# A change to a kernel

A Trainium2 kernel in raw Bass. Each change is traced through the code before it is run; then its result is given, and at the end why.

## The inputs

From the reference program:

~~~python
D_MODEL = 1024
BATCH = 1
SEQ = 512
DEPTH = 2
GRID_W = 64
CTX_LEN = 256
N_MIXERS = 2
N_SSD_LAYERS = (DEPTH + N_MIXERS - 1) // N_MIXERS
N_ATTN_LAYERS = DEPTH // N_MIXERS
EPS = 1e-6
SSD_EXPAND = 2
D_INNER = SSD_EXPAND * D_MODEL
SSD_HEADDIM = 64
SSD_HEADS = D_INNER // SSD_HEADDIM
SSD_GROUPS = 8
SSD_HPG = SSD_HEADS // SSD_GROUPS
D_STATE = 128
CONV_W = 5
SSD_CHUNK = 128
CONV_DIM = D_INNER + 2 * SSD_GROUPS * D_STATE
SSD_IN_DIM = 2 * D_INNER + 2 * SSD_GROUPS * D_STATE + 2 * SSD_HEADS
HEAD_DIM = 64
N_Q_HEADS = D_MODEL // HEAD_DIM
N_KV_HEADS = 4
Q_PER_KV = N_Q_HEADS // N_KV_HEADS
D_ATTN = N_Q_HEADS * HEAD_DIM
QKV_DIM = (N_Q_HEADS + 2 * N_KV_HEADS) * HEAD_DIM
ROPE_AXIS_DIM = HEAD_DIM // 2
ROPE_THETA = 10000.0
Q_BLOCK = 128
N_EXPERTS = 16
D_EXPERT = D_MODEL
EC_CAPACITY = 2
DEPTH_2 = 1
CHUNK = 64
N_MEM = 256
BRANCH_WIDTH = 512
N_BRANCH = 3
LRU_WIDTH = BRANCH_WIDTH
LRU_BLOCKS = 8
LRU_BLOCK = LRU_WIDTH // LRU_BLOCKS
CONV_WIDTH = 4
LRU_C = 8.0
def setup_inputs(seed=0):
    out = dict(first_inputs(seed))
    for name, value in second_inputs(seed + 1).items():
        if name != "x":
            out[name + "_2"] = value
    return out
def setup_inputs(seed=0):
    import zlib
    import numpy as np
    out = dict(_drawn_inputs(seed))
    spreads = {}
    factors = {'attn_q_norm_w': 8.0,
     'attn_k_norm_w': 8.0,
     'lru_b_a_2': 22.642,
     'lru_b_x_2': 8.0,
     'pool_scale_2': 4.909,
     'b_gate_2': 8.0,
     'g_mix_post_2': 3.454,
     'g_mem_pre_2': 4.44,
     'g_mem_kv_2': 2.959,
     'g_mem_post_2': 13.894,
     'g_ffn_pre_2': 11.422,
     'g_ffn_post_2': 22.021}
    for name, (base, spread) in spreads.items():
        noise = np.random.default_rng([zlib.crc32(name.encode()), seed]).standard_normal(out[name].shape)
        drawn = base * np.exp(spread * noise) if base else spread * noise
        out[name] = __import__('jax').numpy.asarray(drawn.astype(out[name].dtype))
    for name, factor in factors.items():
        out[name] = (out[name] * factor).astype(out[name].dtype)
    return out
~~~

## The kernel

This version passes the check below. Parts that the changes do not touch are left out, as marked.

~~~python
import itertools
from contextlib import ExitStack
import numpy as np
import concourse.bass as bass
from concourse import mybir
F32 = mybir.dt.float32
F32R = mybir.dt.float32r
BF16 = mybir.dt.bfloat16
ALU = mybir.AluOpType
ACT = mybir.ActivationFunctionType
AX = mybir.AxisListType
P = 128
D = 1024
KD = D // P
LAT, CTX = 512, 256
NL, NC = LAT // P, CTX // P
# ... lines 17 to 20 left out
DI = 2048
H = 32
# ... lines 23 to 30 left out
E = 16
# ... lines 32 to 39 left out
AREA = 34848
# ... lines 41 to 66 left out
        first, before = len(self.ends), self.marks
# ... lines 68 to 72 left out
        before, blocks_before, out = self.marks, self.blocks_p, []
# ... lines 74 to 86 left out
        k, ks, cols, _ = blocks[m]
# ... lines 88 to 96 left out
        k, ks, cols, _ = blocks[m]
# ... lines 98 to 154 left out
class Stage:
    def __init__(self, env, base):
        self.env = env
        self.at = base
    def __enter__(self):
        self.es = ExitStack()
        self.bank = self.env.sem_banks[self.env.stage % 2]
# ... lines 162 to 165 left out
    def sb(self, name, shape):
        size = int(np.prod(shape[1:]))
        self.at += size
        assert self.at <= AREA, (name, self.at)
        return carve(self.env, self.at - size, shape)
# ... lines 171 to 174 left out
    def sem(self, name):
        num = self.bank[self.n]
        self.n += 1
        return self.es.enter_context(self.env.nc.semaphore(f"{name}_{self.env.stage}", num))
# ... lines 179 to 196 left out
def carve_r(env, name, at, shape, dtype=F32R):
# ... lines 198 to 213 left out
def setup(env):
    nc, ins = env.nc, env.ins
    with Stage(env, 0) as st:
# ... lines 217 to 233 left out
        ps = env.ps
# ... lines 235 to 241 left out
        def _(pool):
            pool.memset(rows[:], 0.0).then_inc(masks, 1)
            pool.memset(env.ones[:], 1.0)
            pool.memset(env.ident[:], 0.0)
# ... lines 246 to 248 left out
            pool.affine_select(out=env.ident[:], in_=env.ident[:], compare_op=ALU.not_equal, fill=1.0,
# ... lines 250 to 257 left out
            pool.tensor_copy(env.ident_b[:], env.ident[:])
# ... lines 259 to 266 left out
        def _(pe):
            pe.wait_ge(masks, 2)
            pe.wait_ge(loaded, 16 * (len(pieces) + 1))
            for t in range(tiles):
                pe.transpose(ps[:, t, 0:P], rows[:, t, :], env.ident[:]).then_inc(turned, 1)
# ... lines 272 to 287 left out
def col(env, name, i=0):
    a = env.col_at[name] + i
    return env.cols[:, a:a + 1]
class Modulate:
    def __init__(self, env, st, chunks, banks, keep=()):
        self.env, self.chunks, self.banks, self.keep = env, chunks, banks, keep
# ... lines 294 to 311 left out
    def prepare(self, pool):
        pool.memset(self.cond, 0.0)
        pool.tensor_copy(self.pick, self.env.ident[:, 0:2])
        pool.drain()
        pool.tensor_copy(self.cond[:, :, 0:2], self.env.cond[:])
        for j in range(1, 4):
            pool.tensor_tensor(self.pick, self.pick, self.env.ident[:, 32 * j:32 * j + 2], ALU.add)
            pool.drain()
        pool.drain().then_inc(self.ready, 1)
    def products(self, pe, i, k):
        env, bank = self.env, self.banks[0]
# ... lines 323 to 328 left out
        for q in range(KD):
            j = 32 * (q % 4)
            mm = pe.matmul(env.ps[j:j + 32, bank, :], self.cond[:, q, :], w[:, q, :], start=q < 4, stop=q >= 4,
                           skip_group_check=True)
# ... lines 333 to 338 left out
    def sums(self, pe, i):
# ... lines 340 to 349 left out
    def turn(self, pe, i):
        pe.wait_ge(self.added, i + 1)
        for j in range(4):
            a = i * HALF + j * P
            tr = pe.transpose(self.env.ps[:, self.banks[1], 2 * j:2 * j + 2], self.rows[:, a:a + P], self.env.ident[0:2, 0:2])
        tr.then_inc(self.turned, 1)
    def file(self, dve, i):
        env, (layer, c) = self.env, self.chunks[i]
# ... lines 358 to 375 left out
def prologue(env, base, hT):
    ps, ring = env.ps, env.ring_
# ... lines 378 to 380 left out
    with Stage(env, base) as st:
# ... lines 382 to 384 left out
        ss, rstd = st.sb("mean_square", [P, NT]), st.sb("rstd", [P, NT])
# ... lines 386 to 401 left out
        def _(pe):
            def turn(n):
                o, m, u, k = groups[n]
                if n >= 4:
                    pe.wait_ge(out, n - 3)
                pe.wait_ge(scaled, (o + m) // P)
                for j in range(o // P, (o + m) // P):
                    a = j * P - o
                    tr = pe.transpose(ps[:, n % 4, a:a + P], x[:, j, k * P:(k + 1) * P], env.ident[:])
                tr.then_inc(turned, 1)
            for i in range(2):
                mod.products(pe, i, at[i])
                mod.sums(pe, i)
                mod.turn(pe, i)
            for n in range(4):
                turn(n)
            mod.products(pe, 2, at[2])
            for n in range(4, 6):
                turn(n)
            mod.sums(pe, 2)
            for n in range(6, 8):
                turn(n)
            mod.turn(pe, 2)
            mod.products(pe, 3, at[3])
            mod.sums(pe, 3)
            mod.turn(pe, 3)
            for n in range(8, len(groups)):
                turn(n)
        @block.scalar
        def _(act):
# ... lines 432 to 436 left out
            act.activation(rstd, ss, ACT.Sqrt).then_inc(rooted, 1)
# ... lines 438 to 440 left out
            for i in range(NT):
                act.activation(x[:, i, :], x[:, i, :], ACT.Copy, scale=rstd[:, i:i + 1]).then_inc(scaled, 1)
# ... lines 443 to 453 left out
        def _(dve):
# ... lines 455 to 457 left out
            dve.reciprocal(rstd, rstd).then_inc(inverse, 1)
# ... lines 459 to 474 left out
        mm = pe.matmul(out, a, b, start=start and n == 0, stop=stop and n == 2)
    return mm
def norm_turn(env, base, src, hT, groups, width=D, token_out=None, load=None, keep=None, ssd=False, ahead=()):
    parts = isinstance(hT, tuple)
    ps, ring = env.ps, env.ring_
    nt = sum(g[1] for g in groups)
    kd = width // P
    with Stage(env, base) as st:
# ... lines 483 to 489 left out
        rstd = st.sb("rstd", [P, nt])
# ... lines 491 to 495 left out
        whole = st.sb("features", [P, 2, HALF]) if parts else None
# ... lines 497 to 531 left out
        def _(act):
            for i in range(nt + 2):
# ... lines 534 to 541 left out
                if 1 <= i <= nt:
                    act.wait_ge(eps_in, i)
                    act.activation(rstd[:, i - 1:i], ss[:, i - 1:i], ACT.Sqrt).then_inc(rooted, 1)
                if ssd and i >= 2:
                    act.wait_ge(inverse, i - 1)
                    act.activation(xn[:, i - 2, :], src[:, t0 + i - 2, :], ACT.Copy, scale=rstd[:, i - 2:i - 1]).then_inc(scaled, 1)
            n = 0
            for gi, (_, m, sc, sh) in enumerate(groups):
                for k in range(kd):
                    if parts and not sh:
# ... lines 552 to 554 left out
                    elif parts:
# ... lines 556 to 567 left out
        def _(dve):
            for i in range(nt + 2):
# ... lines 570 to 579 left out
                if i >= 2:
                    dve.wait_ge(rooted, i - 1)
                    dve.reciprocal(rstd[:, i - 2:i - 1], rstd[:, i - 2:i - 1]).then_inc(inverse, 1)
                    if not ssd:
                        dve.drain()
                        dve.tensor_scalar(xn[:, i - 2, :], src[:, t0 + i - 2, :], rstd[:, i - 2:i - 1], None, ALU.mult).then_inc(scaled, 1)
            n = 0
            for gi, (_, m, sc, sh) in enumerate(groups):
                for k in range(kd):
                    if parts:
# ... lines 590 to 610 left out
        def _(pe):
            n = 0
            for first, m, _, _ in groups:
                pe.wait_ge(scaled, first - t0 + m)
                for k in range(kd):
# ... lines 616 to 619 left out
                    for j in range(m):
                        tr = pe.transpose(ps[:, n % 8, j * P:(j + 1) * P], xn[:, first - t0 + j, k * P:(k + 1) * P],
                                          env.ident[:])
# ... lines 623 to 640 left out
def ssd_project(env, t, base):
    ps, ring, ins = env.ps, env.ring_, env.ins
    nz, nx = DI // HALF, (DI + 2 * G * NS) // HALF
    ft = nx * 4
    with Stage(env, base) as st:
        tm = st.sb("token_major", [P, 2, TOK])
        zb = st.sb("silu_z", [P, 2, HALF])
        pad = st.sb("padded", [P, 2, PADW])
# ... lines 649 to 666 left out
        parts = [[(all_k, slice(0, 2 * H), 2)]] + [marked(HALF)] * nz + [[(all_k, slice(f * P, (f + 1) * P), 2) for f in range(4)]] * nx
        m0, b0, blocks = ring.marks, ring.blocks_p, []
        for n, chunk in enumerate(parts):
# ... lines 670 to 709 left out
        def _(pe):
# ... lines 711 to 717 left out
            for n in range(nz):
                for b in range(4):
# ... lines 720 to 722 left out
                    for i in range(NT):
# ... lines 724 to 726 left out
                        elif b == 0 and i == 4:
                            pe.wait_ge(out, 2)
                            for j in range(NT):
                                tr = pe.transpose(ps[:, 5, j * 2 * H:(j + 1) * 2 * H], sx[0:2 * H, 0, j * P:(j + 1) * P],
                                                  env.ident[0:2 * H, 0:2 * H])
# ... lines 732 to 743 left out
                    elif b == 2:
                        mod.sums(pe, n)
                    elif b == 3:
                        mod.turn(pe, n)
            g = g0
            def turn(f):
                pe.wait_ge(silu, f + 1)
                if f >= 1:
                    pe.wait_ge(filed, f)
                b = 4
                src = sx[:, f % 2, :]
                for i in range(NT):
                    tr = pe.transpose(ps[:, b + i // 4, (i % 4) * P:(i % 4 + 1) * P], src[:, i * P:(i + 1) * P], env.ident[:])
                tr.then_inc(turned, 1)
            for f in range(ft):
# ... lines 759 to 771 left out
                if 1 <= f <= 24:
                    turn(f - 1)
                n = nz + f // 4
                if n < mod.n:
                    if f % 4 == 1:
                        mod.products(pe, n, at[n])
                    elif f % 4 == 2:
                        mod.sums(pe, n)
                    elif f % 4 == 3:
                        mod.turn(pe, n)
# ... lines 782 to 872 left out
def ssd_scan(env, t, base):
    ps = env.ps
# ... lines 875 to 893 left out
    with Stage(env, base) as st:
# ... lines 895 to 905 left out
        ex = env.parts[:, 0, 0:6 * W4].rearrange("p (b d w) -> p b d w", b=3, d=2)
# ... lines 907 to 915 left out
        sums, sums_e, sums_v = st.sem("sums"), st.sem("sums_exp"), st.sem("sums_neg")
# ... lines 917 to 946 left out
        def _(pe):
            af = flat(t.a[:])
            for b, lhs in enumerate((env.tri[:, 0, :], env.tri[:, 1, :], env.tri[:, 2, :], env.tri[:, 3, :], env.ones[:])):
                mm = pe.matmul(ps[:, b, 0:NT * 2 * H], lhs, af, start=True, stop=True)
            mm.then_inc(sums, 1)
# ... lines 952 to 959 left out
            def front(u):
# ... lines 961 to 963 left out
                for d in range(2):
                    if 2 * u + d >= 3:
                        pe.wait_ge(exp_s, 2 * u + d - 2)
                    pe.matmul(spread_at(u, d), env.ident_b[:], env.mask_b[:, d:d + 1, :].broadcast_to([P, HPG, P]),
                              start=True, stop=False, skip_group_check=True)
                    k = d * G + g
                    pe.matmul(spread_at(u, d), sel[:, k:k + 1].broadcast_to([P, P]), acB[:, c, :], start=False, stop=True,
                              skip_group_check=True).then_inc(bc_s, 1)
# ... lines 972 to 1012 left out
        def _(act):
            act.activation(lndt, t.dt[:], ACT.Ln)
            act.wait_ge(sums, 1)
# ... lines 1016 to 1102 left out
        def _(dve):
            dve.tensor_reduce(blocks_, env.ident[:].rearrange("p (j h) -> p h j", h=HPG), AX.X, ALU.add)
            dve.tensor_reduce(picks, env.ident[:, 0:2 * H].rearrange("p (g h) -> p g h", h=HPG), AX.X, ALU.add)
            dve.drain()
            dve.tensor_reduce(y1[:, 0:2 * G], env.ident[:, 2 * H:P].rearrange("p (g h) -> p g h", h=HPG), AX.X, ALU.add)
# ... lines 1108 to 1159 left out
def project_add(env, base, X, hT, kd, gate=None, norm=None, load=None, out=None, ahead=None):
    ps, ring = env.ps, env.ring_
    nk = -(-kd // KD)
    with Stage(env, base) as st:
        spread = st.sb("row_weights", [P, D])
# ... lines 1165 to 1181 left out
        def _(sp):
            sp.dma_start(spread, (norm if gate is None else gate).partition_broadcast(P)).then_inc(row_in, 16)
# ... lines 1184 to 1206 left out
        def _(act):
# ... lines 1208 to 1215 left out
            if gate is None:
                act.activation(junk[:, 0:1], env.ones[:, 0:1], ACT.Sqrt)
# ... lines 1218 to 1231 left out
        def _(dve):
# ... lines 1233 to 1235 left out
            if gate is not None:
                for n in range(2):
                    h = slice(n * HALF, (n + 1) * HALF)
                    for j in range(NL):
                        dve.wait_ge(ring.done, closed(n, j))
                        dve.tensor_tensor(o[:, j % 2, h], ps[:, 4 * n + j, :], spread[:, h], ALU.mult)
# ... lines 1242 to 1247 left out
            def weigh(n, j):
                h = slice(n * HALF, (n + 1) * HALF)
                dve.wait_ge(squared, n * NL + j + 1)
                dve.tensor_tensor(o[:, j, h], ps[:, 4 * n + j, :], spread[:, h], ALU.mult)
# ... lines 1252 to 1264 left out
def gate_turn(env, base, y, rstd, parts):
    ps, ring = env.ps, env.ring_
    order = list(reversed(range(NT)))
    with Stage(env, base) as st:
# ... lines 1269 to 1274 left out
        bank = lambda p, b: ps[:, 4 * (p % 2) + b, :]
# ... lines 1276 to 1283 left out
        def _(dve):
            def lows(p):
                for b in range(4):
                    dve.wait_ge(high, 4 * p + b + 1)
                    hi, lo = (quad(x, b) for x in parts[order[p]])
                    dve.tensor_tensor(lo, bank(p, b), hi, ALU.subtract).then_inc(low, 1)
# ... lines 1290 to 1296 left out
            dve.tensor_scalar(rstd, rstd, EPS, None, ALU.add).then_inc(eps_in, 1)
            dve.wait_ge(rooted, 1)
            dve.reciprocal(rstd, rstd)
        @block.scalar
        def _(act):
            for p, i in enumerate(order):
                act.wait_ge(gated, p + 1)
                act.drain()
                act.activation(zb[:, p % 2, :], y[:, i, :], ACT.Square, scale=float(DI) ** -0.5,
                               accum_out=rstd[:, i:i + 1]).then_inc(squared, 1)
                for b in range(4):
                    act.wait_ge(turned, 4 * p + b + 1)
                    act.activation(quad(parts[i][0], b), bank(p, b), ACT.Copy).then_inc(high, 1)
            act.wait_ge(eps_in, 1)
            act.activation(rstd, rstd, ACT.Sqrt).then_inc(rooted, 1)
        @block.tensor
        def _(pe):
            for p, i in enumerate(order):
                pe.wait_ge(gated, p + 1)
                for b in range(4):
                    if p >= 2:
                        pe.wait_ge(low, 4 * (p - 2) + b + 1)
                    for k in range(4):
                        a = (4 * b + k) * P
                        tr = pe.transpose(bank(p, b)[:, k * P:(k + 1) * P], y[:, i, a:a + P], env.ident[:])
                    tr.then_inc(turned, 1)
def ssd_out(env, base, X, rstd, parts, gates, load):
    ps, ring = env.ps, env.ring_
    kd, pairs = 2 * KD, KD
    per = pairs - 1 + NT
    with Stage(env, base) as st:
# ... lines 1328 to 1345 left out
        def _(pe):
            for m, (_, ks, cols, _) in enumerate(cuts):
# ... lines 1348 to 1350 left out
                for i in range(NT):
                    if n == 1 and q == 0:
                        pe.wait_ge(out, i + 1)
                    for k in (2 * q, 2 * q + 1):
                        mm = products(pe, ps[:, i, :], tuple(x[:, k, :] for x in parts[i]), (hi[:, k % 2, :], lo[:, k % 2, :]),
# ... lines 1356 to 1370 left out
        def _(dve):
# ... lines 1372 to 1379 left out
            def leave(n):
                h = slice(n * HALF, (n + 1) * HALF)
                for i in range(NT):
                    dve.wait_ge(ring.done, m0 + n * per + pairs + i)
                    dve.scalar_tensor_tensor(o[:, i % 2, :], ps[:, i, :], rstd[:, i:i + 1], rows[:, int(i >= NL), h],
                                             ALU.mult, ALU.mult).then_inc(out, 1)
                    dve.drain()
                    dve.tensor_tensor(X[:, i, h], X[:, i, h], o[:, i % 2, :], ALU.add)
            for m in range(pairs + CUTS - 1):
                low(m)
            dve.wait_ge(rows_in, 16 * len(gates))
            dve.wait_ge(x_in, 16 * len(load))
            leave(0)
            for m in range(pairs + CUTS - 1, 2 * pairs):
                low(m)
            leave(1)
def dispatch(env, layer, X, nt, start, top):
    ps = env.ps
    segs = [(0, NL)] + ([(NL, NC)] if nt > NL else [])
    rows = 16 if nt == NL else 48
    rounds = PICK[0] // 8
    with Stage(env, nt * D) as st:
        xT = st.sb("features", [P, KD, nt * P])
# ... lines 1403 to 1409 stand in the diff
        mx, sm = st.sb("row_max", [P, nt]), st.sb("row_sum", [P, nt])
        aff = st.sb("affinities", [P, NL, rows])
        left = [st.sb(f"left_to_pick{i}", [rows, LAT]) for i in range(2)]
        val = st.sb("picked_values", [rows, PICK[0]])
        twice = [st.sb(f"{n}_twice", [rows, 2, m]) for m in PICK for n in ("index", "value")]
        at_u = st.sb("picked_index", [rows, PICK[0]]).bitcast(mybir.dt.uint32)
        assert st.at <= top
        w_in, squared, eps_in, rooted = st.sem("router_in"), st.sem("squared"), st.sem("eps_in"), st.sem("rooted")
        inverse, stored, kept = st.sem("rstd_ready"), st.sem("rows_stored"), st.sem("sum_kept")
        scaled = st.sem("rows_scaled")
# ... lines 1420 to 1427 stand in the diff
            sp.dma_start(env.sum_dram[layer][0:nt * P, :].rearrange("(t p) d -> p t d", p=P), X[:, 0:nt, :]).then_inc(kept, 16)
            start(sp)
            sp.wait_ge(stored, 16 * nt)
# ... lines 1431 to 1436 stand in the diff
            def turn(i):
                for h in range(2):
                    b = 2 * (i % 3) + h
                    if i >= 3:
                        pe.wait_ge((out_a, out_v)[h], i - 2)
                    for k in range(4):
# ... lines 1443 to 1466 stand in the diff
                tr = pe.transpose(ps[0:rows, 0, i * P:(i + 1) * P], aff[:, i, :], env.ident[:])
            tr.then_inc(by_expert, 1)
            pe.wait_ge(picked, 1)
            for q, x in enumerate(twice[0:2 * len(segs)]):
                tr = pe.transpose(ps[0:2 * PICK[q // 2], 1, 64 * q:64 * q + rows], x.rearrange("p n s -> p (n s)"),
                                  env.ident[0:rows, 0:rows])
            tr.then_inc(by_slot, 1)
        @block.scalar
        def _(act):
            for i in range(nt):
                act.wait_ge(turned, 2 * i + 1)
                act.activation(xT[:, 0:4, i * P:(i + 1) * P], ps[:, 2 * (i % 3), :].rearrange("p (k t) -> p k t", k=4),
                               ACT.Copy).then_inc(out_a, 1)
                act.drain()
                act.activation(junk, X[:, i, :], ACT.Square, scale=float(D) ** -0.5, accum_out=ss[:, i:i + 1]).then_inc(squared, 1)
            act.wait_ge(eps_in, 1)
            act.activation(rstd, ss, ACT.Sqrt).then_inc(rooted, 1)
            act.wait_ge(centred, 1)
            act.activation(lg, lg, ACT.Exp).then_inc(exped, 1)
            act.wait_ge(turned, 2 * nt)
            act.wait_ge(kept, 16)
            for i in range(nt):
                act.activation(X[:, i, :], X[:, i, :], ACT.Copy, scale=rstd[:, i:i + 1]).then_inc(scaled, 1)
                act.wait_ge(scaled, i + 1)
                act.dma_start(env.xn_dram[layer][i * P:(i + 1) * P, :], X[:, i, :]).then_inc(stored, 16)
        @block.vector
        def _(dve):
            def out(i):
                dve.wait_ge(turned, 2 * i + 2)
                dve.tensor_copy(xT[:, 4:8, i * P:(i + 1) * P],
# ... lines 1497 to 1509 stand in the diff
            n = len(segs)
            dve.tensor_copy(shift[:, 0:n, :], ps[:, 7, 0:n * E].rearrange("p (u e) -> p u e", e=E))
            dve.wait_ge(rooted, 1)
            dve.reciprocal(rstd, rstd).then_inc(inverse, 1)
# ... lines 1514 to 1520 stand in the diff
            dve.drain()
            dve.tensor_reduce(mx, lg, AX.X, ALU.max)
            dve.drain()
            dve.tensor_tensor(lg, lg, spread(mx), ALU.subtract).then_inc(centred, 1)
            dve.wait_ge(exped, 1)
            dve.tensor_reduce(sm, lg, AX.X, ALU.add)
            dve.drain()
            dve.reciprocal(mx, sm)
            dve.drain()
            dve.wait_ge(cleared, 1)
            for u, (o, m) in enumerate(segs):
                last = dve.tensor_tensor(aff[:, 0:m, 32 * u:32 * u + E], lg[:, o:o + m, :],
                                         mx[:, o:o + m].unsqueeze(2).broadcast_to([P, m, E]), ALU.mult)
            dve.drain().then_inc(aff_s, 1)
            dve.wait_ge(by_expert, 1)
            a, b = left
            dve.tensor_copy(a, ps[0:rows, 0, :])
            dve.drain()
            for r in range(rounds):
                s = slice(8 * r, 8 * r + 8)
                dve.max(val[:, s], a)
# ... lines 1542 to 1548 left out
            for q, x in enumerate(twice[0:2 * len(segs)]):
# ... lines 1550 to 1554 left out
            dve.tensor_copy(env.picks[0:m, :], ps[0:m, 1, 0:E])
            if nt > NL:
                dve.tensor_scalar(env.picks[m:PICKS, :], ps[0:r, 1, 160:160 + E], float(LAT), None, ALU.add)
            for n in range(2):
                dve.tensor_scalar(env.spots[n * m:(n + 1) * m, :], ps[n * m:(n + 1) * m, 1, 0:E], 2.0, float(n), ALU.mult, ALU.add)
            dve.tensor_copy(env.gates[:], ps[:, 1, 64:64 + E])
            if nt > NL:
                for n in range(2):
                    dve.tensor_scalar(env.spots_c[n * r:(n + 1) * r, :], ps[n * r:(n + 1) * r, 1, 160:160 + E], 2.0,
                                      float(2 * LAT + n), ALU.mult, ALU.add)
                dve.tensor_copy(env.gates_c[:], ps[0:2 * r, 1, 224:224 + E])
def experts_columns(env, layer, X, nt, stream):
    ps, ring = env.ps, env.ring_
    L, R = PICK
    ctx = nt > NL
    segs = [(0, L)] + ([(L, R)] if ctx else [])
    S = sum(m for _, m in segs)
    with Stage(env, 0) as st:
# ... lines 1573 to 1584 left out
        g0, a0, a1 = layer * 16 * (E // 2), layer * 32 * E, 32 if ctx else 16
# ... lines 1586 to 1600 left out
        def _(sp):
# ... lines 1602 to 1606 left out
            stream.load_to(sp, CHUNKS * E)
            for n in range(CHUNKS * E - len(stream.slots), CHUNKS * E):
# ... lines 1609 to 1612 left out
            sp.wait_ge(added, a0 + a1 * E)
# ... lines 1614 to 1617 left out
        def _(pool):
# ... lines 1619 to 1627 left out
            for e in range(E):
# ... lines 1629 to 1637 left out
                if e + 2 < E:
                    gather(e + 2)
        @block.tensor
        def _(pe):
            def groups(bank, n, xs, ws, first, last):
                for i, (x, w) in enumerate(zip(xs, ws)):
                    mm = pe.matmul(ps[i * n:(i + 1) * n, bank, :], x, w, start=first, stop=last, skip_group_check=True)
                return mm
            def turn_gathered(e):
                pe.wait_ge(gathered[e % 2], g0 + 16 * (e // 2 + 1))
                for k in range(KD):
                    tr = pe.transpose(ps[:, T + k // 4, k % 4 * S:(k % 4 + 1) * S], rows_in[e % 2][:, k * P:(k + 1) * P],
                                      env.ident[0:S, 0:S])
# ... lines 1651 to 1678 left out
            for e in range(E):
# ... lines 1680 to 1686 left out
                if e + 1 < E:
                    turn_gathered(e + 1)
                if ctx:
                    pe.wait_ge(hc_s, e + 1)
                    for j in range(4):
                        tr = pe.transpose(ps[:, C, j * 2 * R:(j + 1) * 2 * R], sc[:, j * P:(j + 1) * P], env.ident[0:2 * R, 0:2 * R])
                    tr.then_inc(tc_s, 1)
                pe.wait_ge(h_s, e + 1)
                for j in range(4):
                    tr = pe.transpose(ps[:, G, j * P:(j + 1) * P], h[:, j * P:(j + 1) * P], env.ident[:])
# ... lines 1697 to 1717 left out
        def _(act):
            def gathered_out(e):
                act.wait_ge(turned, e + 1)
                for k in range(KD):
                    for u, (o, m) in enumerate(segs):
# ... lines 1723 to 1728 left out
            for e in range(E):
# ... lines 1730 to 1737 left out
                if e + 1 < E:
# ... lines 1739 to 1743 left out
        def _(dve):
            dve.wait_ge(g2_in, a1 * 2)
            for e in range(E):
# ... lines 1747 to 1764 left out
def expert_stream(env, layer):
    area = [carve(env, AREA - (i + 1) * SLOT, [P, SLOT]) for i in range(6)]
    ring = [env.ring[:, (env.moe_at[layer] + c) % SLOTS, :] for c in range(SLOTS)]
    slots = area[:3] + ring + [env.parts[:, i, :] for i in range(2)] + area[3:]
# ... lines 1769 to 1773 left out
def project(env, base, jobs, mix=None):
    ps, ring = env.ps, env.ring_
    with Stage(env, base) as st:
# ... lines 1777 to 1781 left out
        if mix is not None:
            sums = [st.sb(f"window_sum{i}", [P, PAD15 + LAT]) for i in range(2)]
# ... lines 1784 to 1802 left out
        def _(dve):
# ... lines 1804 to 1829 left out
            for g in range(4):
                dve.wait_ge(left, 9 + g)
                src, step = mix.pool[:, g, :], 1
                for r in range(g + 1):
                    dst = sums[r % 2]
# ... lines 1835 to 1893 left out
def attend_masked_pairs(env, base, q, k, v, mask, oT, scale):
    ps = env.ps
    n_units, n_pairs = 4 * NL, 4
    with Stage(env, base) as st:
        prob, pT = st.sb("probabilities", [P, 2, 2, LAT]), st.sb("probabilities_turned", [P, 2, 2, LAT])
        spread = st.sb("inverses_spread", [P, 2, 2 * P])
# ... lines 1900 to 1906 left out
        both = lambda n: ps[:, 2 * (n % 2):2 * (n % 2) + 2, 0:keys(n)]
# ... lines 1908 to 1912 left out
        def _(pe):
            def scores(n):
# ... lines 1915 to 1918 left out
                for r in range(2):
                    pe.matmul(both(n)[:, r, :], env.ident_b[:], mask[:, t, 0:m], start=True, stop=False, skip_group_check=True)
                for r in range(2):
                    mm = pe.matmul(both(n)[:, r, :], q[rows[r], p, t * P:(t + 1) * P], k[rows[r], 0:m], start=False, stop=True,
                                   skip_group_check=True)
                mm.then_inc(score, 1)
            def turn(n):
                for r in range(2):
                    pe.wait_ge(exped, 2 * n + r + 1)
                    for t in range(tiles(n)):
                        w = slice(t * P, (t + 1) * P)
                        tr = pe.transpose(both(n)[:, r, w], prob[:, n % 2, r, w], env.ident[:])
                    tr.then_inc(turned, 1)
            def output(n):
# ... lines 1933 to 1937 left out
                for t in range(tiles(n)):
                    for r in range(2):
                        pe.matmul(ps[rows[r], 6 + m % 2, a:a + P], v[:, t, :], pT[:, n % 2, r, t * P:(t + 1) * P], start=t == 0,
                                  stop=t == tiles(n) - 1, skip_group_check=True)
                pe.wait_ge(inverse, n + 1)
                for r in range(2):
                    mm = pe.matmul(ps[rows[r], 6 + m % 2, 2 * P + a:3 * P + a], stat[:, n % 4, 3, r:r + 1].broadcast_to([P, HD]),
                                   env.ident[:], start=True, stop=True, skip_group_check=True)
# ... lines 1946 to 1948 left out
            for n in range(n_units):
                if n + 1 < n_units:
                    scores(n + 1)
                turn(n)
# ... lines 1953 to 1971 left out
        def _(dve):
            def maxima(n):
                dve.wait_ge(score, n + 1)
                dve.tensor_reduce(stat[:, n % 4, 0, :], both(n), AX.X, ALU.max)
# ... lines 1976 to 1983 left out
            def scale_out(m):
                dve.wait_ge(outs, m + 1)
                b, a = ps[:, 6 + m % 2, :], m % 2 * 2 * P
                dve.tensor_copy(spread[:, m % 2, :], b[:, 2 * P:4 * P])
                dve.drain()
                dve.tensor_tensor(oT[:, m // 2, a:a + 2 * P], b[:, 0:2 * P], spread[:, m % 2, :], ALU.mult).then_inc(scaled, 1)
# ... lines 1990 to 1998 left out
def attend_heads(env, base, heads, keys, scale, width):
    ps = env.ps
    kt, n_steps = keys // P, NL * len(heads)
    with Stage(env, base) as st:
# ... lines 2003 to 2020 left out
        def _(pe):
# ... lines 2022 to 2031 left out
            def turn_probabilities(n):
# ... lines 2033 to 2037 left out
                for t in range(kt):
                    tr = pe.transpose(ps[:, 4 + t // 4, (t % 4) * P:(t % 4 + 1) * P], prob[:, n % 2, t * P:(t + 1) * P], env.ident[:])
# ... lines 2040 to 2082 left out
        def _(dve):
# ... lines 2084 to 2097 left out
            def maximum(n):
                dve.wait_ge(score, n + 1)
                s = ps[:, 2 * (n % 2):2 * (n % 2) + 2, :].rearrange("p a b -> p (a b)")[:, 0:keys]
                dve.tensor_reduce(stat[:, n % 4, 0:1], s, AX.X, ALU.max)
# ... lines 2102 to 2112 left out
def attend_pairs(env, base, pairs, keys, scale):
    ps = env.ps
    kt = keys // P
    n_units = NL * len(pairs)
    with Stage(env, base) as st:
# ... lines 2118 to 2141 left out
        def _(pe):
            def scores(n):
# ... lines 2144 to 2148 left out
                for r, a, b in ((0, HALF, keys), (1, 2 * keys - HALF, 2 * keys), (0, 0, HALF), (1, keys, 2 * keys - HALF)):
                    if (r, a) == (0, 0):
                        pe.wait_ge(middle, n + 1)
                    mm = pe.matmul(spot(n, a, b), qs[r][:, i], ks[r][:, a - r * keys:b - r * keys], start=True, stop=True,
                                   skip_group_check=True)
# ... lines 2154 to 2156 left out
            def turn(n):
                for t in range(2 * kt):
                    if t == 0:
                        pe.wait_ge(exped, 2 * n + 1)
                    if t == 4:
                        pe.wait_ge(exped, 2 * n + 2)
                    tr = pe.transpose(spot(n, t * P, (t + 1) * P), prob[:, n % 2, t * P:(t + 1) * P], env.ident[:])
                    if t % 4 == 3:
                        tr.then_inc(turned, 1)
            def output(n):
# ... lines 2167 to 2173 left out
                for t in range(kt):
                    for r in range(2):
                        b = r * keys + t * P
                        pe.matmul(ps[rows[r], 6 + m % 2, a:a + P], vs[t], pT[:, n % 2, b:b + P], start=t == 0, stop=t == kt - 1,
                                  skip_group_check=True)
                pe.wait_ge(inverse, n + 1)
                for r in range(2):
                    mm = pe.matmul(ps[rows[r], 6 + m % 2, 2 * P + a:3 * P + a], one(n, r, 3).broadcast_to([P, HD]), env.ident[:],
                                   start=True, stop=True, skip_group_check=True)
# ... lines 2183 to 2185 left out
            for n in range(n_units):
                if n + 1 < n_units:
                    scores(n + 1)
                turn(n)
# ... lines 2190 to 2219 left out
        def _(dve):
            def maxima(n):
                dve.wait_ge(score, n + 1)
                dve.tensor_reduce(stat[:, 2 * (n % 4):2 * (n % 4) + 2, 0], spot(n, 0, 2 * keys).rearrange("p (r k) -> p r k", r=2),
                                  AX.X, ALU.max)
# ... lines 2225 to 2260 left out
def project_qkv(env, base, q, kv, h, qT, kT):
    ps, ins, ring = env.ps, env.ins, env.ring_
# ... lines 2263 to 2265 left out
    with Stage(env, base) as st:
# ... lines 2267 to 2273 left out
        turned, out_a, out_v = st.sem("turned"), st.sem("turned_copied_by_act"), st.sem("turned_copied_by_dve")
# ... lines 2275 to 2289 left out
        flow = lambda n: (out_a, acts(n + 1)) if by_act[n] else (out_v, n + 1 - acts(n + 1))
# ... lines 2291 to 2293 left out
        def evacuate(eng, n):
            dst = kT[:, turns[n][1], :] if turns[n][0] is kv else qT[:, turns[n][1], :]
            eng.wait_ge(turned, n + 1)
            if by_act[n]:
                eng.activation(dst, turned_at(n), ACT.Copy).then_inc(out_a, 1)
            else:
                eng.tensor_copy(dst, turned_at(n)).then_inc(out_v, 1)
# ... lines 2301 to 2319 left out
        def _(pe):
            def turn(n):
                src, j, nt = turns[n]
                if n < 3:
                    pe.wait_ge(left, NT + 2 * NL)
                else:
                    pe.wait_ge(*flow(n - 3))
                pe.wait_ge(ready, 1 if src is kv else 2 + j // 4)
                v = turned_at(n)
                for t in range(nt):
                    w = slice(t * P, (t + 1) * P)
                    if src is kv:
                        for r in range(2):
                            tr = pe.matmul(v[r * HD:(r + 1) * HD, w], kv[:, t, j * HD:(j + 1) * HD], env.ident[:], start=True, stop=True,
                                           skip_group_check=True)
                    else:
                        tr = pe.transpose(v[:, w], q[:, t, j * P:(j + 1) * P], env.ident[:])
                tr.then_inc(turned, 1)
            m = 0
            for j, (_, _, nt) in enumerate(jobs):
                for b in range(4):
# ... lines 2341 to 2352 left out
                    if j >= 1 and b % 2 == 0:
                        mod.sums(pe, 2 * j - 2 + b // 2)
                    if b % 2 == 1 and j + b > 1:
                        if j >= 1:
                            mod.turn(pe, 2 * j - 2 + b // 2)
                        mod.products(pe, 2 * j - 1 + b // 2, at_mod[2 * j - 1 + b // 2])
            turn(0)
            turn(1)
            mod.sums(pe, 4)
            turn(2)
            turn(3)
            mod.turn(pe, 4)
            mod.products(pe, 5, at_mod[5])
            turn(4)
            turn(5)
            mod.sums(pe, 5)
            turn(6)
            turn(7)
            mod.turn(pe, 5)
            for i in (6, 7):
                mod.products(pe, i, at_mod[i])
                mod.sums(pe, i)
                mod.turn(pe, i)
            for n in range(8, 12):
                turn(n)
# ... lines 2378 to 2411 left out
        def _(dve):
# ... lines 2413 to 2417 left out
            def scale(j, x, nt, nh, wait):
# ... lines 2419 to 2424 left out
                dve.tensor_reduce(r, sq[:, 0:n * HD].rearrange("p (n e) -> p n e", e=HD), AX.X, ALU.add)
# ... lines 2426 to 2511 left out
    def __init__(self, env, st, h, chunks, banks, bufs, gs=None):
        ring = env.ring_
        self.env, self.h, self.chunks, self.banks, self.bufs = env, h, chunks, banks, bufs
# ... lines 2515 to 2556 left out
def recurrence(env, base, wg, ua, softplus, gate, yT, h, chunks, vT, v, wi):
    ps, ins = env.ps, env.ins
    with Stage(env, base) as st:
# ... lines 2560 to 2562 left out
        sums, sig, th, done = st.sem("gate_sums"), st.sem("sigmoids"), st.sem("tanh_sqrt"), st.sem("tile_done")
# ... lines 2564 to 2574 left out
        def _(pe):
            for c in range(4):
# ... lines 2577 to 2584 left out
                mm.then_inc(sums, 1)
            for t in range(NL):
                pe.transpose(ps[:, 6, t * HD:(t + 1) * HD], vT[HD:P, t * P:(t + 1) * P], env.ident[HD:P, HD:P])
                tr = pe.transpose(ps[:, 7, t * 8:(t + 1) * 8], vT[0:8, t * P:(t + 1) * P], env.ident[0:8, 0:8])
# ... lines 2589 to 2592 left out
        def _(act):
            gates.highs(act, 0)
            for pair in ((0, 1), (2, 3)):
                for c in pair:
                    act.wait_ge(sums, c + 1)
# ... lines 2598 to 2633 left out
def index_masks(env, base, qi, ki, wi, mask, pooled, yT, r, h, chunks):
    ps = env.ps
    heads, chunk, top_k = 8, 64, 128
    with Stage(env, base) as st:
        both = st.sb("scores_and_left_to_pick", [P, 2, 2, LAT])
# ... lines 2639 to 2643 left out
        logit, relu, used = st.sem("logits"), st.sem("relu_done"), st.sem("relu_used")
# ... lines 2645 to 2652 left out
        def _(pe):
            def logits(t):
                for h in range(heads):
                    n = heads * t + h
                    if n >= 4:
                        pe.wait_ge(relu, n - 3)
                    b = slice((h % 2) * 64, (h % 2 + 1) * 64)
                    pe.matmul(ps[:, n % 4, 0:(t + 1) * P], qi[b, h // 2, t * P:(t + 1) * P], ki[b, 0:(t + 1) * P],
                              start=True, stop=True).then_inc(logit, 1)
            for t, units in enumerate(((0, 2), (2, 3), (3, 7), (7, gates.n))):
                logits(t)
# ... lines 2664 to 2724 left out
    ps, ring = env.ps, env.ring_
# ... lines 2726 to 2777 left out
    ps, ring = env.ps, env.ring_
# ... lines 2779 to 2831 left out
def build(nc, ins, out):
    env = Env()
    env.nc, env.ins, env.out, env.stage, env.col_at = nc, ins, out, 0, {}
    def dram(name, shape):
        return nc.dram_tensor(name, shape, F32).ap()
    env.mod_dram = dram("mod_rows_dram", (2, 2, 6 * D))
    env.gate_dram = dram("gate_dram", (24, P, LAT))
    env.rows_dram = dram("rows_dram", (NL, P, D))
    env.xn_dram = [dram(f"normed_rows{i}", (n, D)) for i, n in enumerate((TOK, LAT))]
    env.sum_dram = [dram(f"summed_rows{i}", (n, D)) for i, n in enumerate((TOK, LAT))]
    env.z_dram = dram("z_dram", (NT, P, DI))
    env.x_dram = dram("x_dram", (NT, P, DI))
    env.b_dram = dram("b_dram", (NT, P, G * NS))
    env.bt_dram = dram("bt_dram", (P, G, TOK))
    env.ct_dram = dram("ct_dram", (P, G, TOK))
    def kview(w, cols):
        return w[:, cols].rearrange("(k p) n -> p k n", p=P)
    with ExitStack() as es:
        sb = lambda name, shape: es.enter_context(nc.sbuf_tensor(name, shape, F32))
        env.tiles, env.area_at = 0, -(-nc.sbuf_base // 32) * 32
        env.area = sb("area", [P, AREA])
        env.ring = sb("ring", [P, SLOTS, SLOT])
        env.parts_at = -(-nc.sbuf_base // 32) * 32
        env.parts = sb("weight_parts", [P, 2, CUTS * CUT])
        env.hi = nc.alloc_sbuf_tensor_at("weights_high", [P, CUTS, CUT], F32R, offset=env.parts_at)
        env.lo = nc.alloc_sbuf_tensor_at("weights_low", [P, CUTS, CUT], F32R, offset=env.parts_at + 4 * CUTS * CUT)
        env.cols = sb("param_columns", [P, 3 * P])
        env.ident, env.ones, env.iota = sb("identity", [P, P]), sb("ones", [P, P]), sb("iota", [P, 16])
        env.picks = es.enter_context(nc.sbuf_tensor("picked_rows", [PICKS, E], mybir.dt.uint32))
        env.gates, env.gates_c = sb("picked_gates", [P, E]), sb("picked_context_gates", [2 * PICK[1], E])
        env.spots = es.enter_context(nc.sbuf_tensor("picked_half_rows", [P, E], mybir.dt.uint32))
        env.spots_c = es.enter_context(nc.sbuf_tensor("picked_context_half_rows", [2 * PICK[1], E], mybir.dt.uint32))
        env.ident_b = es.enter_context(nc.sbuf_tensor("identity_bf16", [P, P], BF16))
        env.mask_b = es.enter_context(nc.sbuf_tensor("order_mask", [P, 2, P], BF16))
        env.tri = sb("triangles", [P, 4, P])
        env.cond, env.modc = sb("conditions", [P, KD, 2]), sb("modulation_columns", [P, 4, 2, KD])
        env.dtb, env.zero = sb("dt_bias", [P, 2 * H]), sb("zero", [P, 8])
        env.ps = es.enter_context(nc.psum_tensor("ps", [P, 8, HALF], F32))
        env.landed = [es.enter_context(nc.semaphore(f"slot{i}_landed")) for i in range(SLOTS)]
        env.marks = es.enter_context(nc.semaphore("matmul_marks"))
        env.mod_used, env.mods = es.enter_context(nc.semaphore("mod_chunks_used")), 0
        env.x0_in = es.enter_context(nc.semaphore("first_rows_in"))
        env.cut_sems = [es.enter_context(nc.semaphore(n)) for n in ("low_parts_by_pool", "high_parts_by_marks")]
        env.streamed = [[es.enter_context(nc.semaphore(f"layer{n}_chunk{i}_landed")) for i in range(SLOTS + 2 + 6)] for n in range(2)]
        env.gathered = [es.enter_context(nc.semaphore(f"{n}_rows_gathered")) for n in ("even", "odd")]
        env.added = es.enter_context(nc.semaphore("expert_rows_added"))
        banks = []
        for b in range(2):
            held = ExitStack()
            nums = [held.enter_context(nc.semaphore(f"bank{b}_{i}")).num for i in range(32)]
            banks.append((held, nums))
        env.sem_banks = [nums for _, nums in banks]
        for held, _ in banks:
# ... lines 2885 to 2921 left out
        env.ring_, env.moe_at = Ring(env, chunks), moe_at
        env.ring_.limit = moe_at[0]
        X = carve(env, 0, [P, NT, D])
# ... lines 2925 to 2932 left out
        env.x0, env.xin = carve(env, b1, [P, NT, D]), [src for _, src in xin]
# ... lines 2934 to 2941 left out
        top, rstd = NT * D + NT * 2 * DI, carve(env, AREA - 8, [P, NT])
# ... lines 2943 to 2962 left out
        project_add(env, at, X, oT, KD, gate=env.mod_dram[1, 0, 2 * D:3 * D], ahead=lambda sp: stream.load_to(sp, SLOTS + 1))
# ... lines 2964 to 3025 left out
        project_add(env, at, X, oT, 4, norm=ins["g_mem_post_2"][0])
# ... lines 3027 to 3061 left out
~~~

## The check

Each version is built for the chip and then run in the instruction-level simulator with its race detector on. The run must end, and the outputs must be finite and agree with the reference within bounds. A version can fail by a data race, a semaphore race, a deadlock, NaN or inf, wrong values, a read of memory that it has not written, or a refusal by the build. The simulator fills memory that was never written with NaN and refuses most reads of bytes that still belong to an earlier tile.

## Change 1, to the kernel above

~~~diff
--- before.py
+++ after.py
@@ -1403,7 +1403,8 @@
         junk = st.sb("squares", [P, D])
         ss, rstd = st.sb("mean_square", [P, nt]), st.sb("rstd", [P, nt])
         rw = st.sb("router_w", [P, KD, E])
-        rws = st.sb("router_scaled", [P, 2, KD, E])
+        rws = st.sb("router_scaled", [P, 2, KD, 32])
+        quarters, gather_sum = st.sb("quarter_logits", [P, nt * P]), st.sb("gather_sum", [P, E])
         rwb = st.sb("router_shifted", [P, 2, KD, E])
         shift = st.sb("logit_shift", [P, 2, E])
         lg = st.sb("logits", [P, nt, E])
@@ -1420,8 +1421,11 @@
         turned, out_a, out_v = st.sem("turned"), st.sem("even_halves_out"), st.sem("odd_halves_out")
         router, shifted, logit = st.sem("router_ready"), st.sem("shift_summed"), st.sem("logits_done")
         centred, exped, cleared, aff_s = st.sem("centred"), st.sem("exp_done"), st.sem("affinities_cleared"), st.sem("aff_ready")
+        padded, sums, sums_out = st.sem("router_padded"), st.sem("quarters_summed"), st.sem("quarters_out")
         by_expert, picked, by_slot = st.sem("aff_turned"), st.sem("picks_ready"), st.sem("picks_turned")
         block = st.block()
+        parts = [(0, 6, 0, NL)] + ([(1, 7, 64, NC)] if nt > NL else [])
+        at_logits = 352
         @block.sync
         def _(sp):
             sp.dma_start(rw, env.ins["moe_router_w"][layer].rearrange("(k p) e -> p k e", p=P)).then_inc(w_in, 16)
@@ -1431,6 +1435,7 @@
             sp.wait_ge(kept, 16)
         @block.gpsimd
         def _(pool):
+            pool.memset(rws, 0.0).then_inc(padded, 1)
             pool.memset(aff, -1.0).then_inc(cleared, 1)
         @block.tensor
         def _(pe):
@@ -1443,24 +1448,36 @@
                         a = (4 * h + k) * P
                         tr = pe.transpose(ps[:, b, k * P:(k + 1) * P], X[:, i, a:a + P], env.ident[:])
                     tr.then_inc(turned, 1)
-            def logits(i):
-                pe.wait_ge(out_a, i + 1)
-                pe.wait_ge(out_v, i + 1)
-                for k in range(KD):
-                    mm = pe.matmul(ps[:, 6, i * E:(i + 1) * E], xT[:, k, i * P:(i + 1) * P], rws[:, int(i >= NL), k, :],
-                                   start=k == 0, stop=k == KD - 1)
-                return mm
-            turn(0)
-            turn(1)
+            def quarter_logits(u):
+                _, bank, col_, m = parts[u]
+                o = u * NL * P
+                pe.wait_ge(out_a, u * NL + m)
+                pe.wait_ge(out_v, u * NL + m)
+                for r in range(2):
+                    for g in range(4):
+                        k = 4 * r + g
+                        mm = pe.matmul(ps[32 * g:32 * g + 32, bank, col_:col_ + m * P], rws[:, u, k, :], xT[:, k, o:o + m * P],
+                                       start=r == 0, stop=r == 1, skip_group_check=True)
+                mm.then_inc(sums, 1)
+            for i in range(3):
+                turn(i)
             pe.wait_ge(router, 1)
-            for u in range(len(segs)):
-                for k in range(KD):
-                    mm = pe.matmul(ps[:, 7, u * E:(u + 1) * E], env.ones[:], rwb[:, u, k, :], start=k == 0, stop=k == KD - 1)
+            n = len(segs)
+            for k in range(KD):
+                mm = pe.matmul(ps[:, 7, 0:n * E], env.ones[:], rwb[:, 0:n, k, :], start=k == 0, stop=k == KD - 1)
             mm.then_inc(shifted, 1)
-            for i in range(nt):
-                if i + 2 < nt:
-                    turn(i + 2)
-                mm = logits(i)
+            for i in range(3, min(nt, NL + 1)):
+                turn(i)
+            quarter_logits(0)
+            for i in range(NL + 1, nt):
+                turn(i)
+            if n > 1:
+                quarter_logits(1)
+            for u, _, _, m in parts:
+                pe.wait_ge(sums_out, u + 1)
+                for i in range(u * NL, u * NL + m):
+                    mm = pe.matmul(ps[:, 7, at_logits + i * E:at_logits + (i + 1) * E], quarters[:, i * P:(i + 1) * P], gather_sum,
+                                   start=True, stop=True)
             mm.then_inc(logit, 1)
             pe.wait_ge(aff_s, 1)
             for i in range(NL):
@@ -1497,13 +1514,24 @@
                                 ps[:, 2 * (i % 3) + 1, :].rearrange("p (k t) -> p k t", k=4)).then_inc(out_v, 1)
             out(0)
             dve.wait_ge(w_in, 16)
+            dve.wait_ge(padded, 1)
             for u in range(len(segs)):
                 spread = lambda q: env.modc[:, q, u, :].unsqueeze(2).broadcast_to([P, KD, E])
-                dve.tensor_tensor(rws[:, u, :, :], rw, spread(3), ALU.mult)
+                dve.tensor_tensor(rws[:, u, :, 0:E], rw, spread(3), ALU.mult)
                 dve.tensor_tensor(rwb[:, u, :, :], rw, spread(2), ALU.mult)
+            dve.tensor_reduce(gather_sum, env.ident[:].rearrange("p (g c) -> p c g", g=4)[:, 0:E, :], AX.X, ALU.add)
             dve.drain().then_inc(router, 1)
-            for i in range(1, nt):
+            def quarters_out(u):
+                _, bank, col_, m = parts[u]
+                dve.wait_ge(sums, u + 1)
+                dve.tensor_copy(quarters[:, u * NL * P:(u * NL + m) * P], ps[:, bank, col_:col_ + m * P]).then_inc(sums_out, 1)
+            for i in range(1, min(nt, NL + 1)):
                 out(i)
+            quarters_out(0)
+            for i in range(NL + 1, nt):
+                out(i)
+            if nt > NL:
+                quarters_out(1)
             dve.wait_ge(squared, nt)
             dve.tensor_scalar(ss, ss, EPS, None, ALU.add).then_inc(eps_in, 1)
             dve.wait_ge(shifted, 1)
@@ -1514,7 +1542,7 @@
             dve.drain()
             dve.wait_ge(logit, 1)
             spread = lambda v: v.unsqueeze(2).broadcast_to([P, nt, E])
-            dve.tensor_tensor(lg, ps[:, 6, 0:nt * E].rearrange("p (i e) -> p i e", e=E), spread(rstd), ALU.mult)
+            dve.tensor_tensor(lg, ps[:, 7, at_logits:at_logits + nt * E].rearrange("p (i e) -> p i e", e=E), spread(rstd), ALU.mult)
             dve.drain()
             for u, (o, m) in enumerate(segs):
                 dve.tensor_tensor(lg[:, o:o + m, :], lg[:, o:o + m, :], shift[:, u:u + 1, :].broadcast_to([P, m, E]), ALU.add)
~~~

### Trace

**Step 1. The hunks, in order.**
- Buffers: `rws` widens to [P, 2, KD, 32]. New are `quarters` [P, nt*P] and `gather_sum` [P, 16].
- Semaphores: `padded`, `sums` and `sums_out` are new. `parts` gives (u=0, bank 6, col 0, 4 tiles) and, if nt=6, (u=1, bank 7, col 64, 2 tiles). `at_logits` is 352.
- Pool: a memset of `rws` that increments `padded`.
- PE: `logits(i)` into bank 6 becomes `quarter_logits(u)` into four 32-partition strips. The shift sum for both segments is one 8-matmul chain into bank 7, cols 0 to n*16. The gathering matmuls write bank 7 from col 352.
- DVE: waits `padded`, writes `rws[..., 0:E]`, builds `gather_sum`, and copies quarters out of banks 6 and 7.
- DVE: `lg` is read from bank 7, col 352, instead of bank 6.

**Step 2. Is the arithmetic the same?** For strip g, r=0 and r=1 accumulate k=g and k=4+g, so partition 32g+c holds the sum over two k blocks for expert c, tokens along the free axis. The stationary operand is 32 columns and the output starts at 0, 32, 64 or 96, which matches a column tile. The moving width is 512 at most, one bank. `gather_sum[p, c]` sums `ident[p, 32g+c]` over g, so it is 1 when p mod 32 equals c. `quarters[:, tile i].T @ gather_sum` then gives [128 tokens, 16], the full sum over eight k. Values agree.

**Step 3. Are unwritten bytes read?** Columns 16 to 31 of `rws` come from `pool.memset(rws, 0.0).then_inc(padded, 1)`. DVE waits `padded` before writing 0:E, and PE waits `router`, incremented by a drain after those writes. Strip rows 16 to 31 are therefore zeros in PSUM, and `quarters` holds all 128 partitions. `gather_sum` is also written ahead of the `router` drain. With nt=4 only u=0 of `rws` is used. Nothing unwritten is read.

**Step 4. Do the accumulate flags interfere?** In bank 6 each `start` at r=0 clears its own quadrant only; the other strips' bits stay. In bank 7 the shift chain ends (k=7) before `quarter_logits(1)` starts. Its `start` clears bits, not data, as the Trainium skill's PSUM page states, so the shift sums at cols 0:32 survive. The gathering matmuls start and stop alone, after the quarters are complete. The columns 0:32, 64:320 and 352:448 are disjoint. No sum is lost.

**Step 5. Can the engines block each other, nt=6?** PE: turns 0, 1, 2 need no outs. It waits `router`; DVE reaches it after `out(0)` (turned 2). Shift chain. turn(3) needs outs 1, turn(4) needs outs 2. DVE runs out(1) to out(4), the last needing turned 10, which turn(4) gives. `quarter_logits(0)` needs out_a and out_v at 4, then increments `sums` to 1, and `quarters_out(0)` follows. turn(5) needs outs 3. DVE's out(5) needs turned 12. `quarter_logits(1)` needs outs 6, sets `sums` to 2. Every wait is met. For nt=4, `min(4, 5)` stops at turn(3), and again all waits close. Counts on the new semaphores each come from one engine in order, so no wait has two possible meanings.

**Step 6. Do the semaphore numbers and space fit?** The dispatch lines show 21 semaphores; three more make 24, against 32 per bank. SBUF growth is 2*8*16 + nt*128 + 16 words, 1040 for nt=6; the total needs `PICK` and `top`, which are not printed here.

**Step 7. Which accesses share bank 7?** PE's tail reads:
`for u, _, _, m in parts: pe.wait_ge(sums_out, u + 1)`, then matmuls to `ps[:, 7, at_logits + ...]`.
For nt=6, u=0: PE waits only `sums_out` 1, which comes from `quarters_out(0)`, the copy out of bank 6. Then it writes bank 7 at cols 352 to 416 on all 128 partitions, four matmuls.
What does DVE do at that time? After `quarters_out(0)` it runs `out(5)` and then `quarters_out(1)`, which waits `sums` 2 and reads `ps[:, 7, 64:320]`. `sums` reaches 2 on the last matmul of `quarter_logits(1)`, which sits immediately ahead of the gathering matmuls on PE. So the moment that lets DVE start reading bank 7 is also when PE goes on to write bank 7. `sums_out` is already 1 well before, since DVE raised it ahead of out(5), which PE needed for out_v 6. Nothing orders the four writes with that read.

**Step 8. Do disjoint columns save it?** The Trainium skill's PSUM page says that two engines on the same bank and 32-partition quadrant at once collide even at different addresses, that the hardware does not arbitrate, and that reads come back wrong. Both accesses span all four quadrants of bank 7. The race stands. The passing code respects banks in this way: in `attend_pairs`, `if t == 4: pe.wait_ge(exped, 2 * n + 2)` holds back the whole second bank.

**Step 9. Is there a second pair?** DVE later does `dve.tensor_copy(shift[:, 0:n, :], ps[:, 7, 0:n * E]...)`. Its waits on PE include `shifted` and, earlier, `sums`; `logit` is waited on only afterwards. For nt=4, PE writes bank 7 cols 352:416 after `sums_out` 1, while DVE goes from `quarters_out(0)` to that copy. For nt=6 the matmuls of tiles 4 and 5 after `sums_out` 2 meet it likewise. Before the change the logits went to bank 6, so this copy had bank 7 to itself. Here too no semaphore closes the pair.

**Step 10. Other banks.** Bank 6 is written by `quarter_logits(0)` only and read after `sums` 1; this is ordered. Banks 0 to 5 keep their out waits. The `lg` read waits `logit`, after the last PE write; ordered.

**Step 11. Weighing.** Values, flags, waits and first writes hold. The fault is bank 7: gathering matmuls against `quarters_out(1)`, and against the shift copy, in both dispatch calls. The first is nearly certain to overlap, because `sums` 2 releases DVE just as PE reaches writes with an already satisfied wait. The forecast is a data race, as a PSUM bank conflict; the remaining doubt is whether the detector counts disjoint columns of one bank.

Verdict before the run: it fails with a data race (chance of passing: 14 in 100).

### Result

The version failed with a data race.

~~~text
PsumBankConflict: PSUM bank conflict (core 0): DVE READ(ps) and the earlier PE WRITE(ps) both use PSUM bank 7, partitions 0-31, and nothing orders them: the earlier instruction is PE instruction #3926 and engine DVE is only synchronized with PE instructions through #3922.
Prior Instruction I-9012 :  PE Matmult out=[dt.float32@ps_set+3984:[[4096, 128], [1, 16]]] in=[dt.float32@area_set+14732:[[34848, 128], [1, 16]], dt.float32@area_set+14348:[[34848, 128], [1, 128]]] start_tensor_calc=True stop_tensor_calc=True tile_size=(128, 128) tile_position=(0, 0) 
Current Instruction I-9101 : DVE TensorCopy wait:S[quarters_summed_7]>=2 out=[dt.float32@area_set+14476:[[34848, 128], [1, 256]]] in=[dt.float32@ps_set+3648:[[4096, 128], [1, 256]]]  update:S[quarters_out_7]++1
~~~

## Trying a fix

Step 7 found it. PE's output 3984 is bank 7, column 400: tile 3's gathering matmul, #3926. DVE's read at 3648 is `quarters_out(1)`, synchronized through #3922. Logits need a bank DVE no longer reads; bank 6 is free after `sums_out` 1, which cures step 9's shift copy too.

~~~diff
--- before.py
+++ after.py
@@ -1477,5 +1477,5 @@
                 pe.wait_ge(sums_out, u + 1)
                 for i in range(u * NL, u * NL + m):
-                    mm = pe.matmul(ps[:, 7, at_logits + i * E:at_logits + (i + 1) * E], quarters[:, i * P:(i + 1) * P], gather_sum,
+                    mm = pe.matmul(ps[:, 6, at_logits + i * E:at_logits + (i + 1) * E], quarters[:, i * P:(i + 1) * P], gather_sum,
                                    start=True, stop=True)
             mm.then_inc(logit, 1)
@@ -1543,5 +1543,5 @@
             dve.wait_ge(logit, 1)
             spread = lambda v: v.unsqueeze(2).broadcast_to([P, nt, E])
-            dve.tensor_tensor(lg, ps[:, 7, at_logits:at_logits + nt * E].rearrange("p (i e) -> p i e", e=E), spread(rstd), ALU.mult)
+            dve.tensor_tensor(lg, ps[:, 6, at_logits:at_logits + nt * E].rearrange("p (i e) -> p i e", e=E), spread(rstd), ALU.mult)
             dve.drain()
             for u, (o, m) in enumerate(segs):
~~~

The gathering matmuls overwrite bank 6 only after `sums_out` 1 reports that its strips are copied out, and DVE reads it next after `logit`. Bank 7's last PE write then precedes `sums` 2, or `shifted` for nt=4, so both DVE copies are ordered. Columns 352 to 448 fit, and no buffer or semaphore is added. What remains is a later fault hidden so far, such as picks altered by the new order of summation. Chance of passing: 88 in 100.

The patched version passed the check.

The pass fits the forecast: with the gathered logits in bank 6, the bank conflict is gone and the values agree with the reference; the patched version was not run on a chip. The patch cures the fault. It adds no wait and gives up no part of the change, since PE already waited for `sums_out` before gathering. The shift copy is cured by the same move, though no run tested it alone.

## Why change 1 failed

The rule comes from the PSUM page of the Trainium skill: two engines on one bank × quadrant at the same time collide, disjoint columns included; the checker refuses such a pair when nothing orders it. Before the change the logits went to bank 6, which DVE read only after `logit`.

A run on a chip would be exposed to it: that page reports status 1004 and mostly wrong data for colliding reads. No chip run is shown.

The trace in hindsight. The forecast was right, and by the real cause. Step 7 decided it. The recounted numbers hold: 21 + 3 semaphores, 1040 words, turned 10 and 12, columns 352 to 416.

Step 8's remark on `attend_pairs` ("holds back the whole second bank") rests on the left-out definition of `spot`, a guess that the finding did not need. The doubt over disjoint columns is settled: columns 64 to 319 against 400 to 415 were refused.

Step 9's second pair, the shift copy against the gathering matmuls, follows from the code, but no run shows it.

To carry over. When a change places several products in one PSUM bank at separate columns, list for every other engine's access to that bank the TensorE writes issued after the increment it waits on. Where they share a 32-partition quadrant with the access and no draining all-engine barrier lies between, a wait on one side or the other must order them (one wait may serve several writes), or one of the two must go to another bank or quadrant. The same holds between ScalarE and VectorE.
